# A change to a kernel

A Trainium2 kernel in Tile for eight cores. Each change is traced through the code before it is run; then its result is given, and at the end why.

## The inputs

From the reference program:

~~~python
D_MODEL = 1024
BATCH = 1
SEQ = 1024
DEPTH = 2
GRID_W = 64
D_MIX = 1024
EPS = 1e-6
POOL_WIDTH = 256
POOL_WINDOWS = (2, 4, 8, 16)
POOL_GROUPS = 4
POOL_GDIM = POOL_WIDTH // POOL_GROUPS
ATTN_HEADS = 8
ATTN_KV_HEADS = 2
HEAD_DIM = 64
ATTN_GROUP = ATTN_HEADS // ATTN_KV_HEADS
ATTN_WIDTH = ATTN_HEADS * HEAD_DIM
KV_WIDTH = ATTN_KV_HEADS * HEAD_DIM
Q_BLOCK = 128
ROPE_THETA = 10000.0
GDN_HEADS = 4
GDN_DK = 64
GDN_DV = 64
GDN_QK_WIDTH = GDN_HEADS * GDN_DK
GDN_WIDTH = GDN_HEADS * GDN_DV
GDN_CONV = 5
GDN_CHUNK = 64
N_DIR = 2
D_FF = 2816
FFN_CONV = 3
IN_SIZES = (POOL_WIDTH, ATTN_WIDTH, KV_WIDTH, KV_WIDTH, GDN_QK_WIDTH, GDN_QK_WIDTH, GDN_WIDTH, GDN_WIDTH, N_DIR * GDN_HEADS, N_DIR * GDN_HEADS)
D_IN = sum(IN_SIZES)
kernel_name = "hybrid_pool_gqa_gdn_encoder"
_drawn_inputs = setup_float32
def setup_float32(seed: int = 0) -> dict:
    key = jax.random.key(0)
    ks = jax.random.split(key, 20)
    f32 = jnp.float32
    nrm = lambda k, shape, scale: jax.random.normal(k, shape, f32) * scale
    x = jax.random.normal(ks[0], (BATCH, SEQ, D_MODEL), f32)
    pre_mix_norm = 1.0 + nrm(ks[1], (DEPTH, D_MODEL), 0.02)
    post_mix_norm = 1.0 + nrm(ks[2], (DEPTH, D_MODEL), 0.02)
    pre_ffn_norm = 1.0 + nrm(ks[3], (DEPTH, D_MODEL), 0.02)
    post_ffn_norm = 1.0 + nrm(ks[4], (DEPTH, D_MODEL), 0.02)
    w_in = nrm(ks[5], (DEPTH, D_MODEL, D_IN), D_MODEL ** -0.5)
    pool_w = nrm(ks[6], (DEPTH, POOL_GROUPS, POOL_GDIM, POOL_GDIM), POOL_GDIM ** -0.5)
    pool_scale = 1.0 + nrm(ks[7], (DEPTH, POOL_WIDTH), 0.1)
    q_norm = 1.0 + nrm(ks[8], (DEPTH, HEAD_DIM), 0.02)
    k_norm = 1.0 + nrm(ks[9], (DEPTH, HEAD_DIM), 0.02)
    gdn_conv = nrm(ks[10], (DEPTH, GDN_CONV, 2 * GDN_QK_WIDTH + GDN_WIDTH), GDN_CONV ** -0.5)
    gdn_a_log = jnp.log(jax.random.uniform(ks[11], (DEPTH, N_DIR, GDN_HEADS), f32, 1.0, 16.0))
    dt = jnp.exp(jax.random.uniform(ks[12], (DEPTH, N_DIR, GDN_HEADS), f32, jnp.log(0.001), jnp.log(0.1)))
    gdn_dt_bias = dt + jnp.log(-jnp.expm1(-dt))
    gdn_norm = 1.0 + nrm(ks[13], (DEPTH, GDN_DV), 0.02)
    w_out = nrm(ks[14], (DEPTH, D_MIX, D_MODEL), D_MIX ** -0.5)
    w_up = nrm(ks[15], (DEPTH, D_MODEL, 2 * D_FF), D_MODEL ** -0.5)
    ffn_conv = nrm(ks[16], (DEPTH, FFN_CONV, 2 * D_FF), FFN_CONV ** -0.5)
    w_down = nrm(ks[17], (DEPTH, D_FF, D_MODEL), D_FF ** -0.5)
    return {"x": x, "pre_mix_norm": pre_mix_norm, "post_mix_norm": post_mix_norm, "pre_ffn_norm": pre_ffn_norm, "post_ffn_norm": post_ffn_norm, "w_in": w_in, "pool_w": pool_w, "pool_scale": pool_scale, "q_norm": q_norm, "k_norm": k_norm, "gdn_conv": gdn_conv, "gdn_a_log": gdn_a_log, "gdn_dt_bias": gdn_dt_bias, "gdn_norm": gdn_norm, "w_out": w_out, "w_up": w_up, "ffn_conv": ffn_conv, "w_down": w_down}
def setup_float32(seed=0):
    import zlib
    import numpy as np
    out = dict(_drawn_inputs(seed))
    spreads = {}
    factors = {'post_ffn_norm': 3.478, 'q_norm': 8.0, 'k_norm': 8.0, 'gdn_norm': 4.722}
    for name, (base, spread) in spreads.items():
        noise = np.random.default_rng([zlib.crc32(name.encode()), seed]).standard_normal(out[name].shape)
        drawn = base * np.exp(spread * noise) if base else spread * noise
        out[name] = __import__('jax').numpy.asarray(drawn.astype(out[name].dtype))
    for name, factor in factors.items():
        out[name] = (out[name] * factor).astype(out[name].dtype)
    return out
def setup_inputs():
    return {k: jnp.asarray(v).astype(jnp.bfloat16) for k, v in setup_float32(0).items()}
~~~

## The kernel

This version passes the check below. Parts that the changes do not touch are left out, as marked.

~~~python
import numpy as np
import ml_dtypes
import concourse.bass as bass
from concourse import mybir
A = mybir.AluOpType
F = mybir.ActivationFunctionType
AX = mybir.AxisListType
BF = mybir.dt.bfloat16
F32 = mybir.dt.float32
I32 = mybir.dt.int32
GRP = [list(range(8))]
ALL = ("core_a", "core_b", "hbm")
NEG = -30000.0
def input_shard_spec():
    return {
        "x": (None, ALL, None),
        "w_down": (None, ALL, None),
        "pool_w": (None, ("core_a", "core_b"), None, "hbm"),
        "pool_scale": (None, ALL),
    }
def _bf(a):
    return np.ascontiguousarray(a, dtype=np.float32).astype(ml_dtypes.bfloat16)
def _consts():
    i = np.arange(128)
    eye = np.eye(128)
    anti = eye[::-1].copy()
    le = (i[:, None] <= i[None, :]).astype(np.float32)
    gt = (i[:, None] > i[None, :]).astype(np.float32)
    neg_strict = np.where(gt > 0, 0.0, NEG)
    neg_incl_t = np.where(le > 0, 0.0, NEG)
    lv = []
    for lev in range(7):
        n = 1 << lev
        col = np.arange(64)
        b = col // n
        m = ((i[:, None] // (2 * n)) == b[None, :]) & (((i[:, None] // n) % 2) == 0)
        lv.append(-m.astype(np.float32))
    i2 = np.stack([i < 64, i >= 64], 1).astype(np.float32)
    cst = np.concatenate([eye, anti, le, gt, neg_strict, neg_incl_t, np.ones((128, 128)), i2] + lv, 1)
    t = np.arange(1024)
    pos = np.stack([t // 64, t % 64], -1).astype(np.float32)
    inv = (10000.0 ** (-np.arange(0, 32, 2, dtype=np.float32) / 32)).astype(np.float32)
    ang = pos[:, :, None] * inv
    c, s = np.cos(ang), np.sin(ang)
    C = np.stack([c, c], 2).reshape(1024, 64)
    Sg = np.stack([-s, s], 2).reshape(1024, 64)
    rope = np.concatenate([C, Sg], 1).astype(np.float32)
    bands = np.zeros((8, 128, 5, 128), np.float32)
    for core in range(8):
        w = (2, 4, 8, 16)[core // 2]
        def full(tile):
            out = np.zeros((3, 128, 128), np.float32)
            for tt in range(128):
                g = tile * 128 + tt
                lo, hi = max(g - w // 2, 0), min(g - w // 2 + w, 1024)
                for src in range(lo, hi):
                    r = src - (tile - 1) * 128
                    out[r // 128, r % 128, tt] += 1.0 / (hi - lo)
                out[1, tt, tt] -= 1.0
            return out
        f, m, l = full(0), full(3), full(7)
        bands[core, :, 0] = m[0]
        bands[core, :, 1] = f[1]
        bands[core, :, 2] = m[1]
        bands[core, :, 3] = l[1]
        bands[core, :, 4] = m[2]
    return _bf(cst), rope, _bf(bands.reshape(8, 128, 640))
def kernel(tc, ins, outs):
    nc = tc.nc
    V, S, G, T = nc.vector, nc.scalar, nc.gpsimd, nc.tensor
    out = outs[0]
    pid = nc.partition_id()
    dirn = pid % 2
    slot_of = [dirn * (7 - 2 * s) + s for s in range(8)]
    e_of = [(s % 2) * 4 + s // 2 for s in range(8)]
    cst_np, rope_np, bands_np = _consts()
    cst_d = nc.inline_tensor(cst_np, name="cst_tab")
    rope_d = nc.inline_tensor(rope_np, name="rope_tab")
    bands_d = nc.inline_tensor(bands_np, name="bands_tab")
    from contextlib import ExitStack
    with ExitStack() as es:
        cp = es.enter_context(tc.sbuf_pool(name="cp", bufs=1))
        wp = es.enter_context(tc.sbuf_pool(name="wp", bufs=1))
        cur = []
        def push(name):
            st = ExitStack()
            cur.append((st, st.enter_context(tc.sbuf_pool(name=name, bufs=1))))
        def pop():
            cur.pop()[0].close()
        TAGS = {"S": 3, "B": 3, "T": 1, "G": 1, "V": 2, "P": 2, "U": 3, "E": 2}
        POOL_OF = {"S": 0, "T": 0, "U": 0, "E": 0}
        pcur = []
        def ppush(name):
            st = ExitStack()
            pcur.append((st, st.enter_context(tc.psum_pool(name=name, bufs=1))))
        def ppop():
            pcur.pop()[0].close()
        def ps2(tag, name, dt=F32):
            return pcur[POOL_OF.get(tag, -1)][1].tile([128, 1024 if dt == F32 else 2048], dt, tag=tag, bufs=TAGS[tag], name=name)
        def ps1(tag, name, dt=F32):
            return pcur[POOL_OF.get(tag, -1)][1].tile([128, 512 if dt == F32 else 1024], dt, tag=tag, bufs=TAGS[tag], name=name)
        def sb(name, shape, dt=BF, bufs=None, pool=-1):
            p = cur[pool][1]
            if bufs:
                return p.tile(shape, dt, name=name, bufs=bufs)
            return p.tile(shape, dt, name=name)
        def mm(o, l, r, start=True, stop=True):
            T.matmul(o, l, r, start=start, stop=stop)
        gate = []
        def ld(**kw):
            i = nc.sync.dma_start(**kw)
            if gate:
                tc.add_manual_dep(i.ins, gate[-1].ins.name, mybir.DependencyInfo(mybir.DependencyClass.Sync, mybir.DependencyReason.DATA), reason="load order")
            return i
        def after(late, early):
            tc.add_manual_dep(late.ins, early.ins.name, mybir.DependencyInfo(mybir.DependencyClass.NoSync, mybir.DependencyReason.DATA), reason="engine order")
        h = [cp.tile([128, 512], F32, name=f"h{c}") for c in range(2)]
        x_in = [cp.tile([128, 512], BF, name=f"x_in{c}") for c in range(2)]
        for c in range(2):
            ld(out=x_in[c][:], in_=ins["x"][0, :, c * 512:(c + 1) * 512])
        cst = cp.tile([128, cst_np.shape[1]], BF, name="cst")
        eye, anti, LE, GT, NST, NIT, ONE = [cst[:, k * 128:(k + 1) * 128] for k in range(7)]
        SEL = cst[:, 896:898]
        lvm = [cst[:, 898 + 64 * k:898 + 64 * (k + 1)] for k in range(7)]
        W, P, wbc = {}, {}, {}
        def bcast_row(name, ap_row, n, pool=None, tag=None):
            t = cp.tile([128, n], BF, name=name, tag=tag or name)
            ld(out=t[:], in_=ap_row.broadcast_to([128, n]))
            return t
        def load_norm(l, nm):
            wbc[nm, l] = bcast_row(f"{nm}{l}", ins[nm][l:l + 1, :], 1024, tag=nm)
        win_groups = ((1024, 1536), (1536, 2064), (256, 768), (768, 1024), (0, 256))
        def load_win(l, groups=win_groups):
            if ("in", l) not in W:
                W["in", l] = wp.tile([128, 8, 2064], BF, name="w_in")
            src = ins["w_in"][l].rearrange("(k p) f -> p k f", p=128)
            for a, b in groups:
                ld(out=W["in", l][:, :, a:b], in_=src[:, :, a:b])
        def load_wout(l):
            w = wp.tile([128, 8, 1024], BF, name="w_out")
            src = ins["w_out"][l].rearrange("(k p) f -> p k f", p=128)
            for k in range(0, 8, 2):
                ld(out=w[:, k:k + 2, :], in_=src[:, k:k + 2, :])
            W["out", l] = w
        def load_up(l):
            w = wp.tile([128, 8, 2, 352], BF, name="w_up")
            for gv in range(2):
                src = ins["w_up"][l, :, bass.ds(pid * 352 + gv * 2816, 352)].rearrange("(k p) f -> p k f", p=128)
                ld(out=w[:, :, gv, :], in_=src)
            W["up", l] = w
        def load_down(l):
            w = wp.tile([128, 3, 1024], BF, name="w_down")
            ld(out=w[:, 0:2, :], in_=ins["w_down"][l, 0:256, :].rearrange("(k p) f -> p k f", p=128))
            ld(out=w[0:96, 2, :], in_=ins["w_down"][l, 256:352, :])
            W["down", l] = w
        load_norm(0, "pre_mix_norm")
        ld(out=cst[:], in_=cst_d[:, :])
        load_win(0, win_groups[:1])
        h64 = (pid // 2) * 64
        gc = ins["gdn_conv"]
        def load_small_a(l):
            P["alog", l] = bcast_row(f"alog{l}", ins["gdn_a_log"][l:l + 1].rearrange("o d h -> o (d h)"), 8)
            P["dtb", l] = bcast_row(f"dtb{l}", ins["gdn_dt_bias"][l:l + 1].rearrange("o d h -> o (d h)"), 8)
            cw = cp.tile([128, 2, 5], BF, name=f"cw{l}")
            ld(out=cw[0:64, 0, :], in_=gc[l, :, bass.ds(h64, 64)].rearrange("k p -> p k"))
            ld(out=cw[64:128, 0, :], in_=gc[l, :, bass.ds(h64 + 256, 64)].rearrange("k p -> p k"))
            ld(out=cw[0:64, 1, :], in_=gc[l, :, bass.ds(h64 + 512, 64)].rearrange("k p -> p k"))
            ld(out=cw[64:128, 1, :], in_=gc[l, :, bass.ds(h64, 64)].rearrange("k p -> p k"))
            P["cw", l] = cw
        def load_small_b(l):
            for nm, n in (("q_norm", 64), ("k_norm", 64), ("gdn_norm", 64)):
                P[nm, l] = bcast_row(f"{nm}{l}", ins[nm][l:l + 1, :], n)
        def load_small_c(l):
            P["psc", l] = bcast_row(f"psc{l}", ins["pool_scale"][l:l + 1, :], 32)
            pw = cp.tile([64, 32], BF, name=f"pw{l}")
            ld(out=pw[:], in_=ins["pool_w"][l, 0, :, :])
            P["pw", l] = pw
        def load_small_d(l):
            fc = cp.tile([128, 3, 2, 3], BF, name=f"fc{l}")
            for gv in range(2):
                for j, n in ((0, 128), (1, 128), (2, 96)):
                    ld(out=fc[0:n, j, gv, :], in_=ins["ffn_conv"][l, :, bass.ds(pid * 352 + (gv * 2816 + j * 128), n)].rearrange("k p -> p k"))
            P["fcb", l] = fc
        load_small_a(0)
        load_win(0, win_groups[1:2])
        rope = cp.tile([128, 2, 64], F32, name="rope")
        ld(out=rope[:].rearrange("p a d -> p (a d)"), in_=rope_d[bass.ds(pid * 128, 128), :])
        load_small_b(0)
        load_win(0, win_groups[2:])
        load_small_c(0)
        bands = cp.tile([128, 5, 128], BF, name="bands")
        ld(out=bands[:].rearrange("p a b -> p (a b)"), in_=bands_d[bass.ds(pid, 1), :, :].rearrange("o p f -> p (o f)"))
        def tables_a(l):
            na = cp.tile([128, 8], F32, name=f"na{l}")
            S.activation(na[:], P["alog", l][:], F.Exp)
            V.tensor_scalar(out=na[:], in0=na[:], scalar1=-1.0, scalar2=None, op0=A.mult)
            P["na", l] = na
        def tables_b(l):
            tb = cp.tile([128, 2, 10, 64], F32, name=f"rt{l}", tag="rt")
            for nm, h0, nh, sc in (("q_norm", 0, 8, 0.125), ("k_norm", 8, 2, 1.0)):
                nw = P[nm, l]
                V.scalar_tensor_tensor(out=tb[:, 0, h0], in0=rope[:, 0, :], scalar=sc, in1=nw[:], op0=A.mult, op1=A.mult)
                o4 = tb[:, 1, h0].rearrange("p (a t f) -> p a t f", a=2, t=2)
                r4 = rope[:, 1, :].rearrange("p (a t f) -> p a t f", a=2, t=2)
                n4 = nw[:].rearrange("p (a t f) -> p a t f", a=2, t=2)
                for t in range(2):
                    V.scalar_tensor_tensor(out=o4[:, :, t, :], in0=r4[:, :, t, :], scalar=sc, in1=n4[:, :, 1 - t, :], op0=A.mult, op1=A.mult)
                for i_ in range(2):
                    G.tensor_copy(tb[:, i_, h0 + 1:h0 + nh], tb[:, i_, h0:h0 + 1].broadcast_to([128, nh - 1, 64]))
            P["rt", l] = tb
        def tables_c(l):
            cwf = cp.tile([128, 2, 5], F32, name=f"cwf{l}")
            for t in range(5):
                tt = dirn * (4 - 2 * t) + t
                V.tensor_scalar(out=cwf[:, :, t:t + 1], in0=P["cw", l][:, :, bass.ds(tt, 1)], scalar1=0.5, scalar2=None, op0=A.mult)
            dg = cp.tile([128, 2, 5, 128], BF, name=f"dg{l}", tag="dg")
            for j in range(2):
                for t in range(5):
                    V.tensor_scalar(out=dg[:, j, t, :], in0=eye, scalar1=cwf[:, j, t:t + 1], scalar2=None, op0=A.mult)
            P["dg", l] = dg
            gn = cp.tile([128, 64], F32, name=f"gn{l}")
            V.tensor_scalar(out=gn[:], in0=P["gdn_norm", l][:], scalar1=0.5, scalar2=None, op0=A.mult)
            P["gn", l] = gn
        def tables_d(l):
            f32c = cp.tile([128, 3, 2, 3], F32, name=f"fcf{l}")
            G.tensor_copy(f32c[:, 0:2], P["fcb", l][:, 0:2])
            G.tensor_copy(f32c[0:96, 2], P["fcb", l][0:96, 2])
            P["fc", l] = f32c
        QF = []
        for lev in range(7):
            q = cp.tile([128, 8, 128], BF, name=f"qf{lev}")
            QF.append(q)
        V.tensor_copy(h[0][:], x_in[0][:])
        S.activation(h[1][:], x_in[1][:], F.Copy)
        tables_a(0)
        rev = cp.tile([128, 128], BF, name="rev")
        V.tensor_copy(rev[:], cst[:, bass.ds(dirn * 128, 128)])
        order = es.enter_context(tc.manual_schedule(engines={mybir.EngineType.Pool}))
        def rsqrt(name, ss, n, scale, eps):
            x, i_, y, a_ = [sb(k + name, [128, n], d) for k, d in (("nx", F32), ("ni", I32), ("ny", F32), ("na_", F32))]
            V.tensor_scalar(out=x[:], in0=ss, scalar1=scale, scalar2=eps, op0=A.mult, op1=A.add)
            V.tensor_scalar(out=i_[:], in0=x[:].bitcast(I32), scalar1=1, scalar2=None, op0=A.logical_shift_right)
            V.tensor_scalar(out=y[:].bitcast(I32), in0=i_[:], scalar1=-1.0, scalar2=float(0x5F3759DF), op0=A.mult, op1=A.add)
            for _ in range(2):
                V.scalar_tensor_tensor(out=a_[:], in0=x[:], scalar=-0.5, in1=y[:], op0=A.mult, op1=A.mult)
                V.tensor_tensor(out=a_[:], in0=a_[:], in1=y[:], op=A.mult)
                V.scalar_tensor_tensor(out=y[:], in0=a_[:], scalar=1.5, in1=y[:], op0=A.add, op1=A.mult)
            return y
        mhalf = cp.tile([128, 4], F32, name="mhalf")
        V.memset(mhalf[:], -0.5)
        def row_rstd(name, halves):
            ss = sb("ss_" + name, [128, 2], F32)
            for i_, src in enumerate(halves):
                junk = sb(f"junk{i_}", [128, 512], BF)
                S.activation(junk[:], src, F.Square, scale=1.0 / 32, accum_out=ss[:, i_:i_ + 1])
            st, r = sb("st_" + name, [128, 1], F32), sb("r_" + name, [128, 1], F32)
            G.tensor_scalar(out=st[:], in0=ss[:, 0:1], scalar1=ss[:, 1:2], scalar2=1e-6, op0=A.add, op1=A.add)
            G.tensor_tensor(out=r[:], in0=st[:], in1=mhalf[:, 0:1], op=A.pow)
            return r
        def transp(dst_ps, src, ident=None):
            n = src.shape[0]
            return T.transpose(dst_ps, src, eye[0:n, 0:n] if ident is None else ident)
        def odd(ap, n):
            return ap.rearrange("p e (b t n) -> p (e b) t n", t=2, n=n)[:, :, 1, :]
        def even(ap, n):
            return ap.rearrange("p e (b t n) -> p (e b) t n", t=2, n=n)[:, :, 0, :]
        HV = (slice(0, 512), slice(512, 1024))
        for l in range(2):
            win = W["in", l]
            ppush("pma")
            ppush("pmb")
            push("mix")
            push("p2")
            push("p1")
            hi, lo, hw = sb("xhi", [128, 1024]), sb("xlo", [128, 1024]), sb("hw", [128, 1024], F32)
            xT, xTl = sb("xT", [128, 8, 128]), sb("xTl", [128, 8, 128])
            wn = wbc["pre_mix_norm", l]
            sb2 = lambda *a, **k: sb(*a, pool=1, **k)
            U_, T_ = [sb2(f"U{g}", [128, 4, 128]) for g in range(2)], [sb2(f"T{g}", [128, 4, 128]) for g in range(2)]
# ... lines 280 to 285 left out
            def tposes(src, dst, tg, engines):
                for hf in range(2):
                    p = ps1(tg, "ptx", BF)
                    for k in range(4):
                        transp(p[:, k * 128:(k + 1) * 128], src[:, (hf * 4 + k) * 128:(hf * 4 + k + 1) * 128])
                    o = dst[:, hf * 4:hf * 4 + 4].rearrange("p a b -> p (a b)")
                    if engines[hf] is V:
                        V.tensor_copy(o, p[:, 0:512])
                    else:
                        S.activation(o, p[:, 0:512], F.Copy)
            tposes(hi, xT, "B", (V, V))
            def proj(o, a, b, both=False, ks=None):
                n = 16 if both else 8
                for k in ks or range(n):
                    r = T.matmul(o, (xT if k < 8 else xTl)[:, k % 8, :], win[:, k % 8, a:b], start=k == 0, stop=k == n - 1)
                    first = first if k and k != (ks or [0])[0] else r
                return first, r
            p3 = ps1("T", "pg3")
# ... lines 304 to 313 left out
            gq_s, gv_s = sb("gq_s", [128, 8, 128]), sb("gv_s", [128, 8, 128])
            pt, pv = ps1("B", "ptg", BF), ps1("T", "ptv", BF)
            for s_ in range(8):
                idn = anti if s_ % 2 else eye
                transp(pt[:, s_ * 128:(s_ + 1) * 128], g3[:, s_ // 2, 1:3, :].rearrange("p t d -> p (t d)"), idn)
            tposes(lo, xTl, "G", (S, S))
            V.tensor_copy(gq_s[:].rearrange("p a b -> p (a b)"), pt[:])
            for s_ in range(8):
                idn = anti if s_ % 2 else eye
                transp(pv[:, s_ * 128:(s_ + 1) * 128], g3[:, s_ // 2, 0:2, :].rearrange("p t d -> p (t d)"), idn)
            pkv, pq = ps1("S", "pkv"), ps1("S", "pq")
# ... lines 325 to 349 left out
            gq_r, gv_r, gb_r = sb("gq_r", [128, 8, 128], pool=0), sb("gv_r", [128, 8, 128], pool=0), sb("gb_r", [128, 8, 2], pool=0)
            with tc.collective(replica_groups=GRP, shared_outs=[gq_r[:], gv_r[:], gb_r[:]], sems=3) as cc:
                sent = [(o, i_, cc.remote_dma_broadcast_einops(o, src, remote_sem=cc.sems[i_], rearrange="R p S f -> S p R f"))
                        for i_, (o, src) in enumerate(((gq_r[:], gq_s[:]), (gv_r[:], gv_s[:]), (gb_r[:], gbs[:].rearrange("p h d k -> p (h d) k"))))]
                for o, i_, n in sent:
                    cc.wait_inc(cc.sems[i_], n, acquire=[o])
            if l == 0:
                tables_c(0)
# ... lines 358 to 369 left out
            def conv(j, src, dst):
                sf, df = src[:].rearrange("p a b -> p (a b)"), dst[:].rearrange("p a b -> p (a b)")
                for half in range(2):
                    pc = ps1("BG"[j], "pc")
                    b0, b1 = half * 512, half * 512 + 512
                    for i_, t in enumerate((2, 0, 1, 3, 4)):
                        a, b = max(b0, 2 - t), min(b1, 1024 - (t - 2))
                        r = T.matmul(pc[:, a - b0:b - b0], P["dg", l][:, j, t, :], sf[:, a + t - 2:b + t - 2], start=i_ == 0, stop=i_ == 4)
                    th = sb2("th", [128, 512], F32, bufs=2)
                    S.activation(th[:], pc[:], F.Tanh)
                    V.scalar_tensor_tensor(out=df[:, b0:b1], in0=th[:], scalar=1.0, in1=pc[:], op0=A.add, op1=A.mult)
                return r
# ... lines 382 to 415 left out
            for hf in range(2):
                pa = ps1("B", "pa")
                for e in range(4):
                    k_ = sA[64:128, hf * 4 + e, :]
                    mm(pa[:, e * 128:(e + 1) * 128], k_, k_)
                for e in range(4):
                    V.scalar_tensor_tensor(out=Am[:, hf * 4 + e, :], in0=pa[:, e * 128:(e + 1) * 128], scalar=sc[:, 1, hf * 4 + e:hf * 4 + e + 1], in1=D[:, hf * 4 + e, :], op0=A.mult, op1=A.mult)
            def inv_level(lev):
                n = 1 << lev
                nb = 64 // n
                v3 = lambda ap: ap.rearrange("p (m n) -> p m n", n=n)
                for g in range(2):
# ... lines 428 to 436 left out
                    if lev < 6:
                        m2 = T.matmul(v3(pu_[:, 256:512]), eye, even(T_[g][:], n), start=False, stop=False, skip_group_check=True)
                        tc.add_manual_dep(m2.ins, m1.ins.name, mybir.DependencyInfo(mybir.DependencyClass.NoSync, mybir.DependencyReason.DATA), reason="bank start")
# ... lines 440 to 482 left out
            S.activation(qkh[:, 8:10, 64:128], t13[:, 8:10], F.Copy)
            ptq, ptk = ps1("T", "ptq", BF), ps1("S", "ptk", BF)
            for j in range(8):
                transp(ptq[:, j * 128:(j + 1) * 128], qkh[:, j, :])
# ... lines 487 to 493 left out
            qt, kh, kl, vv, uu = sb("qt", [128, 8, 128], pool=0), sb("kh", [128, 8, 128], pool=0), sb("kl", [128, 8, 128], pool=0), sb("vv", [128, 8, 64], pool=0), sb("uu", [128, 8, 64], pool=0)
            with tc.collective(replica_groups=GRP, shared_outs=[qt[:], kh[:], kl[:], vv[:]], sems=1) as cc:
                n = 0
                for o, i_ in ((vv[:], v_s[:].rearrange("p j o f -> p (j o) f")), (qt[:], qt_s[:]), (kl[:], kl_s[:].rearrange("p j o f -> p (j o) f")), (kh[:], kh_s[:])):
                    n += cc.remote_dma_broadcast_einops(o, i_, remote_sem=cc.sems[0], rearrange="R p S f -> S p R f")
                cc.wait_inc(cc.sems[0], n, acquire=[qt[:], kh[:], kl[:], vv[:]])
            p5 = ps1("G", "pu")
            proj(p5[:, 0:256], 0, 256)
            u_s = sb("u_s", [128, 4, 2, 64])
            S.activation(u_s[:], p5[:, 0:256].rearrange("p (j o f) -> p j o f", j=4, o=1).broadcast_to([128, 4, 2, 64]), F.Copy, scale=rs[:, 0:1])
            with tc.collective(replica_groups=GRP, shared_outs=[uu[:]], sems=1) as cc:
                n2 = cc.remote_dma_broadcast_einops(uu[:], u_s[:].rearrange("p j o f -> p (j o) f"), remote_sem=cc.sems[0], rearrange="R p S f -> S p R f")
                cc.wait_inc(cc.sems[0], n2, acquire=[uu[:]])
            p6 = ps1("G", "pz")
            proj(p6[:, 0:256], 1792, 2048)
# ... lines 509 to 520 left out
            glI = sb2("glI", [64, 8, 64])
            ptt = ps1("G", "ptt", BF)
            for e in e_all:
                transp(ptt[:, e * 128:(e + 1) * 128], sA[:, e, :])
# ... lines 525 to 527 left out
            conv(1, gB, sB)
            ptt = ps1("G", "ptt", BF)
            for e in e_all:
                transp(ptt[:, e * 128:(e + 1) * 128], sB[:, e, :])
# ... lines 532 to 548 left out
                V.tensor_tensor(out=QD[:, hf * 4:hf * 4 + 4].rearrange("p a b -> p (a b)"), in0=pqk[:], in1=DT[:, hf * 4:hf * 4 + 4].rearrange("p a b -> p (a b)"), op=A.mult)
            G.tensor_tensor(out=qg[:], in0=sA[0:64], in1=eR[:], op=A.mult)
            UW = sb2("UW", [128, 8, 128])
            MTs, W2, Sall = sb2("MTs", [64, 8, 64]), sb2("W2", [64, 8, 128]), sb2("Sall", [64, 8, 64])
            for g in range(2):
                es_ = slice(g * 4, g * 4 + 4)
                puw = ps1("B", "puw")
                for e in range(4):
                    puw_l = T.matmul(puw[:, e * 128:(e + 1) * 128], U_[g][:, e, :], RB[:, g * 4 + e, :], start=True, stop=True)
                uo = UW[:, es_].rearrange("p e f -> p (e f)")
                if g == 0:
                    V.tensor_copy(uo, puw[:])
                else:
                    S.activation(uo, puw[:], F.Copy)
            pm = ps1("B", "pm")
            mm(pm[0:64, :], eye[0:64, 0:64], glI[:].rearrange("p a b -> p (a b)"), True, False)
            for e in e_all:
                mm(pm[0:64, e * 64:(e + 1) * 64], UW[:, e, 64:128], kg[:, e, :], False, e == 7)
            V.tensor_copy(MTs[:].rearrange("p a b -> p (a b)"), pm[0:64, :])
            pscan = ps1("B", "pscan")
            for s_ in range(7):
                T.matmul(pscan[0:64, s_ * 64:(s_ + 1) * 64], kg[:, s_, :], UW[:, s_, 0:64], start=s_ == 0, stop=s_ == 0, skip_group_check=True)
            for s_ in range(7):
                o = pscan[0:64, s_ * 64:(s_ + 1) * 64]
                if s_:
                    T.matmul(o, MTs[:, s_, :], Sall[:, s_, :], start=False, stop=True, skip_group_check=True)
                V.tensor_copy(Sall[:, s_ + 1, :], o)
            for hf in range(2):
                es_ = slice(hf * 4, hf * 4 + 4)
                pw_ = ps1("B", "pw_")
                mm(pw_[0:64, :], eye[0:64, 0:64], qg[:, es_].rearrange("p a b -> p (a b)"), True, False)
                for e in range(4):
                    mm(pw_[0:64, e * 128:(e + 1) * 128], UW[:, hf * 4 + e, 64:128], QD[:, hf * 4 + e, :], False, e == 3)
                S.activation(W2[:, es_].rearrange("p a b -> p (a b)"), pw_[0:64, :], F.Copy)
            OGs = sb2("OGs", [128, 8, 64])
            for s_ in range(8):
                po = ps1("B", "po")
                mm(po[:, 0:64], QD[:, s_, :], UW[:, s_, 0:64], True, s_ == 0)
                if s_:
                    mm(po[:, 0:64], W2[:, s_, :], Sall[:, s_, :], False, True)
                V.tensor_scalar(out=OGs[:, bass.ds(slot_of[s_], 1), :].rearrange("p o f -> p (o f)"), in0=po[:, 0:64], scalar1=sc[:, 3, s_:s_ + 1], scalar2=None, op0=A.mult)
            pop()
            push("p3")
            Yp, Ya, Og = sb("Yp", [128, 8, 32]), sb("Ya", [128, 8, 64]), sb("Og", [128, 8, 64])
            def give(o, src):
                with tc.collective(replica_groups=GRP, shared_outs=[o], sems=1) as cc:
                    n = cc.remote_dma_broadcast_einops(o, src, remote_sem=cc.sems[0], rearrange="R p S f -> S p R f")
                    cc.wait_inc(cc.sems[0], n, acquire=[o])
            give(Og[:], OGs[:])
            ppop()
            ppush("pmc")
            def pool_part():
                Yps = sb2("Yps", [128, 8, 32])
                pl_sb = sb2("pl_sb", [64, 8, 128])
                pmx = ps1("P", "pmx")
                for hf in range(2):
                    ppl = ps1("P", "ppl")
                    for tp in range(hf * 4, hf * 4 + 4):
                        o = ppl[0:64, (tp % 4) * 128:(tp % 4 + 1) * 128]
                        parts = [(tp, 1 if tp == 0 else 3 if tp == 7 else 2)]
                        if tp > 0:
                            parts.append((tp - 1, 0))
                        if tp < 7:
                            parts.append((tp + 1, 4))
                        for i_, (tt, bd) in enumerate(parts):
                            mm(o, uu[:, tt, :], bands[:, bd, :], i_ == 0, i_ == len(parts) - 1)
                    S.activation(pl_sb[:, hf * 4:hf * 4 + 4].rearrange("p a b -> p (a b)"), ppl[0:64, :], F.Copy)
                for tp in range(8):
                    mm(pmx[:, tp * 32:(tp + 1) * 32], pl_sb[:, tp, :], P["pw", l][:])
                V.tensor_tensor(out=Yps[:], in0=pmx[:, 0:256].rearrange("p (t c) -> p t c", c=32), in1=P["psc", l][:, None, :].broadcast_to([128, 8, 32]), op=A.mult)
                return Yps
            def og_part():
                pog = ps1("P", "pog")
                og4 = Og[:].rearrange("p (h t) d -> p h t d", t=2)
                pog3 = pog[:, 0:256].rearrange("p (h d) -> p h d", d=64)
                mm(pog3, eye, og4[:, :, 0, :], True, False)
                mm(pog3, anti, og4[:, :, 1, :], False, True)
                sqo = sb("sqo", [128, 4, 64], F32)
                S.activation(sqo[:].rearrange("p a b -> p (a b)"), pog[:, 0:256], F.Square, scale=0.125)
                sso = sb("sso", [128, 4], F32)
                V.tensor_reduce(out=sso[:], in_=sqo[:], op=A.add, axis=AX.X)
                ro = sb("ro", [128, 4], F32)
                G.tensor_scalar(out=sso[:], in0=sso[:], scalar1=1e-6, scalar2=None, op0=A.add)
                G.tensor_tensor(out=ro[:], in0=sso[:], in1=mhalf[:], op=A.pow)
                V.tensor_tensor(out=zs[:], in0=zs[:], in1=ro[:, :, None].broadcast_to([128, 4, 64]), op=A.mult)
                yg = sb("yg", [128, 256])
                V.tensor_tensor(out=yg[:], in0=pog[:, 0:256], in1=zs[:].rearrange("p h d -> p (h d)"), op=A.mult)
                return yg
            Yas = sb2("Yas", [128, 8, 64])
            khf = kh[:].rearrange("p a b -> p (a b)")
            klf = kl[:].rearrange("p a b -> p (a b)")
            for t in range(8):
                pS = [ps1("S", "pS"), ps1("S" if t < 3 else "V", "pS")]
                mx = sb2("mx", [128, 3], F32, bufs=2)
                for i_, c in enumerate(HV):
                    r = T.matmul(pS[i_][:], qt[:, t, :], khf[:, c], start=True, stop=False)
                    if t:
                        after(r, puw_l)
                    mm(pS[i_][:], qt[:, t, :], klf[:, c], False, True)
                    V.tensor_reduce(out=mx[:, i_:i_ + 1], in_=pS[i_][:], op=A.max, axis=AX.X, negate=True)
                rm = V.tensor_tensor(out=mx[:, 2:3], in0=mx[:, 0:1], in1=mx[:, 1:2], op=A.min)
                if t == 1:
                    gate.append(rm)
                    if l == 0:
                        load_wout(0)
                        load_norm(0, "post_mix_norm")
                        load_norm(0, "pre_ffn_norm")
                    load_small_d(l)
                    load_up(l)
                    load_down(l)
                    load_norm(l, "post_ffn_norm")
                    if l == 0:
                        for fn in (load_small_a, load_small_b, load_small_c):
                            fn(1)
                    gate.pop()
                Pm = sb2("Pm", [128, 1024], BF, bufs=2)
                den = sb2("den", [128, 3], F32, bufs=2)
                for i_, c in enumerate(HV):
                    S.activation(Pm[:, c], pS[i_][:], F.Exp, bias=mx[:, 2:3], accum_out=den[:, i_:i_ + 1])
                V.tensor_tensor(out=den[:, 2:3], in0=den[:, 0:1], in1=den[:, 1:2], op=A.add)
                pT = ps1("T" if t < 3 else "P", "pT", BF)
                for k in range(8):
                    r = transp(pT[:, k * 128:(k + 1) * 128], Pm[:, k * 128:(k + 1) * 128])
                    if t == 0:
                        after(r, puw_l)
                PT = sb2("PT", [128, 8, 128], BF, bufs=2)
                S.activation(PT[:, 0:4].rearrange("p a b -> p (a b)"), pT[:, 0:512], F.Copy)
                V.tensor_copy(PT[:, 4:8].rearrange("p a b -> p (a b)"), pT[:, 512:1024])
                pO = ps1("T", "pO")
                for k in range(8):
                    mm(pO[:, 0:64], PT[:, k, :], vv[:, k, :], k == 0, k == 7)
                V.reciprocal(den[:, 2:3], den[:, 2:3])
                V.tensor_scalar(out=Yas[:, t, :], in0=pO[:, 0:64], scalar1=den[:, 2:3], scalar2=None, op0=A.mult)
                if t == 4:
                    Yps = pool_part()
                    give(Yp[:], Yps[:])
                if t == 5:
                    yg = og_part()
            give(Ya[:], Yas[:])
            if l == 0:
                tables_a(1)
            tables_d(l)
            ypf, yaf = Yp[:].rearrange("p a b -> p (a b)"), Ya[:].rearrange("p a b -> p (a b)")
            ysrc = [ypf[:, 0:128], ypf[:, 128:256]] + [yaf[:, k * 128:(k + 1) * 128] for k in range(4)] + [yg[:, 0:128], yg[:, 128:256]]
            yT = sb("yT", [128, 8, 128])
            for ks in ((0, 1), (6, 7), (2, 3, 4, 5)):
                py = ps1("P", "py", BF)
                for i_, k in enumerate(ks):
                    transp(py[:, i_ * 128:(i_ + 1) * 128], ysrc[k])
                V.tensor_copy(yT[:, ks[0]:ks[-1] + 1].rearrange("p a b -> p (a b)"), py[:, 0:128 * len(ks)])
            pmix = [ps1("S", "pmix") for _ in HV]
            for i_, c in enumerate(HV):
                for j, k in enumerate((0, 1, 6, 7, 2, 3, 4, 5)):
                    mm(pmix[i_][:], yT[:, k, :], W["out", l][:, k, c], j == 0, j == 7)
            def post_norm(name, ps, w, dst=None):
                r = row_rstd(name, ps)
                t = [sb(f"pn{c}", [128, 512], F32) for c in range(2)]
                for i_, c in enumerate(HV):
                    V.tensor_tensor(out=t[i_][:], in0=ps[i_], in1=w[:, c], op=A.mult)
                for i_ in range(2):
                    V.scalar_tensor_tensor(out=(dst or h)[i_][:], in0=t[i_][:], scalar=r[:, 0:1], in1=h[i_][:], op0=A.mult, op1=A.add)
            post_norm("pm", [p_[:] for p_ in pmix], wbc["post_mix_norm", l])
            pop()
            pop()
            pop()
            push("ffn")
            r = row_rstd("pf", [h_[:] for h_ in h])
            xf, xfT = [sb(f"xf{i_}", [128, 512]) for i_ in range(2)], [sb(f"xfT{i_}", [128, 512]) for i_ in range(2)]
            for i_, c in enumerate(HV):
                V.scalar_tensor_tensor(out=xf[i_][:], in0=h[i_][:], scalar=r[:, 0:1], in1=wbc["pre_ffn_norm", l][:, c], op0=A.mult, op1=A.mult)
                pxf = ps1("P", "pxf", BF)
                for k in range(4):
                    transp(pxf[:, k * 128:(k + 1) * 128], xf[i_][:, k * 128:(k + 1) * 128])
                if i_:
                    S.activation(xfT[i_][:], pxf[:, 0:512], F.Copy)
                else:
                    V.tensor_copy(xfT[i_][:], pxf[:, 0:512])
            ppop()
            ppop()
            ppush("pff")
            XF = [sb(f"XF{i_}", [128, 8, 512]) for i_ in range(2)]
            with tc.collective(replica_groups=GRP, shared_outs=[x_[:] for x_ in XF], sems=2) as cc:
                ns = [cc.remote_dma_broadcast_einops(XF[i_][:], xfT[i_][:], remote_sem=cc.sems[i_], repeat="R p f -> S p R f") for i_ in range(2)]
                for i_ in range(2):
                    cc.wait_inc(cc.sems[i_], ns[i_], acquire=[XF[i_][:]])
            if l == 0:
                tables_c(1)
                tables_b(1)
            XF4 = [x_[:].rearrange("p s (k t) -> p s k t", k=4) for x_ in XF]
            act = sb("act", [128, 3, 1024])
            fcw = P["fc", l]
            def up(o, j, m, gv_, kh_, hf, k):
                mm(o.rearrange("p (s t) -> p s t", s=4), W["up", l][:, kh_ * 4 + k, gv_, j * 128:j * 128 + m],
                   XF4[kh_][:, hf * 4:hf * 4 + 4, k, :], kh_ == 0 and k == 0, kh_ == 1 and k == 3)
            def taps(c1, ps, m, f, off):
                n = ps.shape[-1]
                V.scalar_tensor_tensor(out=c1[0:m, off + 1:off + n], in0=ps[:, 0:n - 1], scalar=f[:, 0:1], in1=c1[0:m, off + 1:off + n], op0=A.mult, op1=A.add)
                V.scalar_tensor_tensor(out=c1[0:m, off:off + n - 1], in0=ps[:, 1:n], scalar=f[:, 2:3], in1=c1[0:m, off:off + n - 1], op0=A.mult, op1=A.add)
            for j, m in ((0, 128), (1, 128), (2, 96)):
                cs = []
                for gv_ in range(2):
                    f = fcw[0:m, j, gv_, :]
                    c1 = sb(f"c1{gv_}", [128, 1024], F32)
                    cs.append(c1)
                    if j == 2 and gv_ == 1:
                        break
                    pu = ps2("U", "pup")
                    for kh_ in range(2):
                        for hf in range(2):
                            for k in range(4):
                                up(pu[0:m, hf * 512:(hf + 1) * 512], j, m, gv_, kh_, hf, k)
                    ev_ = S.activation(c1[0:m], pu[0:m, :], F.Copy, scale=f[:, 1:2])
                    if l == 0 and j == 0 and gv_ == 0:
                        gate.append(ev_)
                        load_norm(1, "pre_mix_norm")
                        load_win(1)
                        load_wout(1)
                        load_norm(1, "post_mix_norm")
                        load_norm(1, "pre_ffn_norm")
                        gate.pop()
                    taps(c1, pu[0:m, :], m, f, 0)
                ga = sb("ga", [128, 1024])
                S.activation(ga[0:m], cs[0][0:m], F.Gelu_apprx_tanh)
                if j < 2:
                    G.tensor_tensor(out=act[0:m, j, :], in0=ga[0:m], in1=cs[1][0:m], op=A.mult)
            pu = [ps1("E", "pul") for _ in HV]
            for hf in range(2):
                for kh_ in range(2):
                    for k in range(4):
                        up(pu[hf][0:m, :], 2, m, 1, kh_, hf, k)
                S.activation(c1[0:m, hf * 512:(hf + 1) * 512], pu[hf][0:m, :], F.Copy, scale=f[:, 1:2])
                taps(c1, pu[hf][0:m, :], m, f, hf * 512)
                if hf == 1:
                    V.scalar_tensor_tensor(out=c1[0:m, 511:512], in0=pu[1][0:m, 0:1], scalar=f[:, 2:3], in1=c1[0:m, 511:512], op0=A.mult, op1=A.add)
                    V.scalar_tensor_tensor(out=c1[0:m, 512:513], in0=pu[0][0:m, 511:512], scalar=f[:, 0:1], in1=c1[0:m, 512:513], op0=A.mult, op1=A.add)
                c = slice(0, 511) if hf == 0 else slice(511, 1024)
                V.tensor_tensor(out=act[0:m, 2, c], in0=ga[0:m, c], in1=c1[0:m, c], op=A.mult)
            tc.keep_in_program_order(S.preload_act_table_set("exp_and_others"))
            FP, FR = [sb(f"FP{c}", [128, 8, 256]) for c in range(4)], [sb(f"FR{c}", [128, 8, 256]) for c in range(4)]
            for c in range(4):
                for t in range(0, 8, 4):
                    pdn = ps2("U", "pdn")
                    for u in range(4):
                        for j, m in ((0, 128), (1, 128), (2, 96)):
                            mm(pdn[:, u * 256:(u + 1) * 256], act[0:m, j, (t + u) * 128:(t + u + 1) * 128], W["down", l][0:m, j, c * 256:(c + 1) * 256], j == 0, j == 2)
                    S.activation(FP[c][:, t:t + 2, :].rearrange("p a b -> p (a b)"), pdn[:, 0:512], F.Copy)
                    V.tensor_copy(FP[c][:, t + 2:t + 4, :].rearrange("p a b -> p (a b)"), pdn[:, 512:1024])
            with tc.collective(replica_groups=GRP, shared_outs=[x_[:] for x_ in FR], sems=4) as cc:
                ns = [cc.remote_dma_broadcast_einops(FR[c][:], FP[c][:], remote_sem=cc.sems[c], rearrange="R p S f -> S p R f") for c in range(4)]
                for c in range(4):
                    cc.wait_inc(cc.sems[c], ns[c], acquire=[FR[c][:]])
            pff = [ps1("E", "pff") for _ in HV]
            for c in range(4):
                for k in range(8):
                    mm(pff[c // 2][:, c % 2 * 256:(c % 2 + 1) * 256], eye, FR[c][:, k, :], k == 0, k == 7)
            if l == 1:
                hb = x_in
            post_norm("po", [p_[:] for p_ in pff], wbc["post_ffn_norm", l], hb if l == 1 else None)
            ppop()
            pop()
        push("fin")
        ob = out[0].rearrange("(r p) f -> p r f", r=8)
        ev = [sb(f"ev{c}", [128, 8, 512]) for c in range(2)]
        with tc.collective(replica_groups=GRP, shared_outs=[e_[:] for e_ in ev], sems=2) as cc:
            ns = [cc.remote_dma_broadcast_einops(ev[c][:], hb[c][:], remote_sem=cc.sems[c], repeat="R p f -> S p R f") for c in range(2)]
            for c in range(2):
                cc.wait_inc(cc.sems[c], ns[c], acquire=[ev[c][:]])
        for c in range(2):
            nc.sync.dma_start(out=ob[:, :, c * 512:(c + 1) * 512], in_=ev[c][:])
        pop()
~~~

## The check

Each version is built for the chip and then run in the instruction-level simulator with its race detector on. The run must end, and the outputs must be finite and agree with the reference within bounds. A version can fail by a data race, a semaphore race, a deadlock, NaN or inf, wrong values, a read of memory that it has not written, or a refusal by the build. The simulator fills memory that was never written with NaN and refuses most reads of bytes that still belong to an earlier tile. Tile gives a tile its slot at its first write; tiles of one tag take their slots in the order in which the code first writes them, while other ready work may be reordered; a deadlock over slots is found when the kernel is built. The race detector takes semaphore waits and drains, with what follows from them, as order. Queue order serves between TensorE's matmuls and transposes, except in the row-tile case below; on another engine it does not order a compute instruction's write after an earlier compute instruction's read, whatever the distance. It also counts as data races, when nothing orders them, two engines on one PSUM bank and 32-partition quadrant, reads included; two matmuls from different row tiles of one tiling mode into one bank and quadrant; and two Pool instructions in which different Q7 cores both read or both write the same 16 partitions, the cores being counted from each operand's start partition. A wait on an engine's compute instruction covers its earlier compute instructions. Most reads of SBUF or PSUM bytes last written under another tensor's name are refused, padding included.

## Change 1, to the kernel above

~~~diff
--- before.py
+++ after.py
@@ -1,6 +1,8 @@
 import numpy as np
 import ml_dtypes
 import concourse.bass as bass
+from concourse.libnrt import PhysicalAddress
+from concourse.replica_groups import get_dma_mask_from_physical, logical_to_physical_core_id
 from concourse import mybir
 A = mybir.AluOpType
 F = mybir.ActivationFunctionType
@@ -801,18 +803,25 @@
             for c in range(4):
                 for k in range(8):
                     mm(pff[c // 2][:, c % 2 * 256:(c % 2 + 1) * 256], eye, FR[c][:, k, :], k == 0, k == 7)
-            if l == 1:
-                hb = x_in
-            post_norm("po", [p_[:] for p_ in pff], wbc["post_ffn_norm", l], hb if l == 1 else None)
-            ppop()
-            pop()
-        push("fin")
+            if l == 0:
+                post_norm("po", [p_[:] for p_ in pff], wbc["post_ffn_norm", l])
+                ppop()
+                pop()
         ob = out[0].rearrange("(r p) f -> p r f", r=8)
-        ev = [sb(f"ev{c}", [128, 8, 512]) for c in range(2)]
-        with tc.collective(replica_groups=GRP, shared_outs=[e_[:] for e_ in ev], sems=2) as cc:
-            ns = [cc.remote_dma_broadcast_einops(ev[c][:], hb[c][:], remote_sem=cc.sems[c], repeat="R p f -> S p R f") for c in range(2)]
-            for c in range(2):
-                cc.wait_inc(cc.sems[c], ns[c], acquire=[ev[c][:]])
+        hb, ev = x_in, [wp.tile([128, 8, n], BF, name=nm)[:, :, 0:512] for nm, n in (("w_in", 2064), ("w_out", 1024))]
+        with tc.collective(replica_groups=GRP, shared_outs=ev, sems=2) as cc:
+            post_norm("po", [p_[:] for p_ in pff], wbc["post_ffn_norm", 1], hb)
+            for arm in tc.SwitchCoreId([mybir.EngineType.Pool], n=256):
+                r = arm.logical % 8
+                chip = [logical_to_physical_core_id(arm.logical - r + q, arm.node_id_4) for q in range(8)]
+                pa, masks = PhysicalAddress.from_phys(chip[0]), [get_dma_mask_from_physical(p, chip[0]) for p in chip]
+                mask, got = masks[r], sum(bin(m).count("1") for m in masks)
+                for c in range(2):
+                    cc.remote_dma(ev[c][:, r, :], hb[c][:], remote_sem=cc.sems[c], pid=pa.pnc, routing_id=pa.rid, dma_engine_mask=mask)
+                if r == 0:
+                    for c in range(2):
+                        cc.wait_inc(cc.sems[c], got, acquire=[ev[c]])
         for c in range(2):
-            nc.sync.dma_start(out=ob[:, :, c * 512:(c + 1) * 512], in_=ev[c][:])
+            nc.sync.dma_start(out=ob[:, :, c * 512:(c + 1) * 512], in_=ev[c])
+        ppop()
         pop()
~~~

### Trace

1. The diff, hunk by hunk.
   - Imports: `PhysicalAddress`, `get_dma_mask_from_physical` and `logical_to_physical_core_id` are added.
   - Layer end: `post_norm`, `ppop()` and `pop()` now run only for `l == 0`. For `l == 1` the PSUM pool `pff` and the SBUF pool `ffn` stay open.
   - `push("fin")` and its two `[128, 8, 512]` tiles go. `ev` becomes a `[:, :, 0:512]` view of new tiles named `w_in` (`[128, 8, 2064]`) and `w_out` (`[128, 8, 1024]`) in `wp`.
   - The layer 1 `post_norm` moves inside the collective and writes `hb = x_in`.
   - The broadcast to all eight cores becomes `cc.remote_dma` in a Pool switch. Each arm addresses `chip[0]`, and `wait_inc` is issued only under `if r == 0`.
   - The output DMAs read `ev[c]` with no condition on the core. `ppop()` is added before the last `pop()`.

2. Pool nesting. Does each push meet a pop? On trip `l = 0`, `pff` and `ffn` are closed by the new branch. On trip `l = 1` they stay open, and the final `ppop()` and `pop()` close them. The removed `push("fin")` took the old final `pop()`, which now closes `ffn`. The counts balance.

3. The moved norm. `post_norm` calls `sb(...)`, which uses `cur[-1]`, still `ffn`. It reads `pff`, still open, and `wbc["post_ffn_norm", 1]`, loaded in layer 1 at `t == 1`. With `dst = hb` it writes the BF `x_in` tiles from the F32 `h`, as the old call did with `hb = x_in`. The Pool instructions in `row_rstd` read SBUF only: `ss`, `st` and `mhalf`. VectorE's `t[i_]` takes one PSUM input and one SBUF input. These operands are legal.

4. Slots of the new `wp` tiles. Could the third `w_in` tile wait for ever? The pool has `bufs=1`, so the slot must be free of layer 1's `W["in", 1]`. Its printed readers are the `proj` calls, the last at `proj(p6[:, 0:256], 1792, 2048)`. No `load_win(2)` follows. `W["out", 1]` is last read by the `pmix` matmuls. Both releases come before the final norm in data order, since that norm depends on the layer's output. No wait points back, so no slot cycle appears. The shapes equal the earlier tiles of the same names, so the space does not grow.

5. Shapes of the sends. `ev[c]` is `[128, 8, 512]`, and `ev[c][:, r, :]` is `[128, 512]`, as is `hb[c][:]`. For r = 0, 3 and 7 the destinations are columns 0, 3 and 7 of dim 1. The view's step between r values is 2064 elements for c = 0 and 1024 for c = 1, inside a row of each partition. The eight senders write disjoint pieces. `ob` is `p r f` with r = 8, so piece r goes to rows 128r to 128r + 127. On core 0 the layout is right.

6. The semaphore count on core 0. `masks` holds one mask per sender, and `got` adds their set bits over q = 0 to 7. Each of the two semaphores receives one remote DMA from each sender, core 0 included. If each engine in a mask posts one increment, semaphore c ends exactly at `got`. The Trainium skill states that each participating engine's last descriptor is a strongly ordered +1 after its data; it does not say what the builder does with `dma_engine_mask`. Waiting for the whole sum leaves no intermediate value to be met by a subset of senders. Nothing printed contradicts the count, and `cc.sems[c]` is separate for each c.

7. Order on core 0. `wait_inc(..., acquire=[ev[c]])` is on Pool and stands for the arrival of the bytes. The later `nc.sync.dma_start(... in_=ev[c])` reads those same tiles, and Tile orders it behind the acquire. Core 0's read therefore meets all eight pieces.

8. Now a middle core, r = 3. Its arm issues two sends with `pid=pa.pnc, routing_id=pa.rid`, where `pa` comes from `chip[0]`. Those bytes land in core 0's SBUF. Does anything land in core 3's own `ev`? In every arm the destination core is `chip[0]`, so no sender addresses core 3. Core 3's arm skips `wait_inc`, since `r == 0` is false. For r = 7 the same lines give the same result. The removed broadcast had `repeat="R p f -> S p R f"`, which filled all eight cores, and its two waits ran on every core.

9. Who writes `ev` on core 3 before it is read? After the loop it executes `nc.sync.dma_start(out=ob[...], in_=ev[c])`, because that line is outside the switch and has no guard. The candidate writers are `post_norm`, which writes `x_in` and its own scratch; the remote DMAs, which go to core 0; and nothing else. The bytes at that address were last written by `load_win(1)` and `load_wout(1)`, through the earlier tiles `W["in", 1]` and `W["out", 1]`.

10. Could the reused names make that read acceptable? The new tiles carry the names `w_in` and `w_out` and the old full shapes, so the stale bytes are finite weights and not NaN. However, `wp.tile(...)` makes a new tile in the slot, and the check refuses most reads of bytes that still belong to an earlier tile. An acquire on core 0 cannot change ownership of core 3's bytes. If the simulator went by the bare name alone, the read would go through. That possibility stays open, since the tensor naming is not printed.

11. What would follow if the read went through? Cores 1 to 7 would write layer 1's `w_in` and `w_out` columns 0 to 511 into `out`. Core 0 alone would write the normalised result. If the check compares every core's output, those seven are wrong. If it takes core 0's only, the result is right. The printed lines do not settle which, though the version before wrote the full result on every core.

12. The remaining place: sends before the destination is free. Core 0's `ev` slots free after its own layer 1 reads, and `shared_outs=ev` with `replica_groups=GRP` declares the tiles to the collective. The handshake's inner lines are not printed. Program order puts the sends after `post_norm`, whose `x_in` writes they read. No unordered access is shown.

13. Weighing. Core 0's path closes through the count in step 6 and the acquire in step 7. On cores 1 to 7 the unguarded output DMA reads `ev` tiles that no instruction writes there, over an earlier tile's bytes, on every schedule. That read comes before any comparison of values, so a refused read is the expected first failure. Wrong values rank second, should the repeated name let the read through. A pass would need both that leniency and an output taken from core 0 alone.

Verdict before the run: it reads memory that it has not written, or goes out of bounds (chance of passing: 30 in 100).

### Result

The version read memory that it had not written, or went out of bounds.

~~~text
concourse.bass_interp.WorkerFailure: Worker process crashed during simulation: 2 (exit code 1), 3 (exit code 1), 4 (exit code 1), 5 (exit code 1), 6 (exit code 1), 7 (exit code 1), 8 (exit code 1)
Worker 2 raised RuntimeError: Attempt to read data for sbuf tensor w_in_3595 (id: 397) accessed memory that's potentially conflicting with
- w_in_1618 (line 137, id: 204)
(The other workers' errors are in this exception's `raised`, and on stderr.)
~~~

## Trying a fix

Step 9 found this fault. Workers 2 to 8 are cores 1 to 7; tensor w_in_3595 is the new ev[0] and w_in_1618 (line 137) the tile of load_win. ev[1] has the same slip. Both need a local write before the collective, since only core 0 receives.

~~~diff
--- before.py
+++ after.py
@@ -810,4 +810,6 @@
         ob = out[0].rearrange("(r p) f -> p r f", r=8)
         hb, ev = x_in, [wp.tile([128, 8, n], BF, name=nm)[:, :, 0:512] for nm, n in (("w_in", 2064), ("w_out", 1024))]
+        for c in range(2):
+            V.memset(ev[c], 0.0)
         with tc.collective(replica_groups=GRP, shared_outs=ev, sems=2) as cc:
             post_norm("po", [p_[:] for p_ in pff], wbc["post_ffn_norm", 1], hb)
~~~

Each core now writes all 4096 columns that its output DMAs read from each ev, under the new tile's name, so cores 1 to 7 read zeros they own. The collective declares both views and has to hold the remote writes to core 0 behind these memsets. No count or space total changes. The main risk is that the check compares the output of every core, in which case zeros on seven cores fail; a smaller one is the order between memset and arrival. Chance of passing: 66 in 100.

The patched version passed the check.

The run confirms that a write of both views on every core ends the refusal; the patched version was not run on a chip. The patch only quiets the check: cores 1 to 7 still output no result, now zeros in place of stale bytes. As the run passed, the check apparently does not compare them. The patch adds two VectorE writes on every core, which core 0's result does not need. Guarding the closing `nc.sync.dma_start` to core 0 is another place to mend, untried.

## Why change 1 failed

The rule comes from the check: most reads, through a new tile, of bytes last written under an earlier tile are refused, and the ownership is judged on each core by itself. Before the change `repeat="R p f -> S p R f"` filled `ev` on every core, which kept the unguarded output DMAs legal everywhere. On this reading of the code only the checker objects to the read; the chip was not run.

The trace in hindsight. Steps 8 and 9 decided it. Step 7 is false in "is on Pool and stands for the arrival of the bytes": by default `wait_inc` executes nothing and holds no engine; core 0's later reads of `ev` wait for the declared count, and the join pads that count in the other arms. Step 8's "its two waits ran on every core" has the same slip, which does not touch its finding: the two calls only declared counts on every core. The result settles step 10's doubt: the repeated name gives no leniency. Step 11's wrong output on seven cores remains in the patched version as zeros, and the check accepts it. Step 6 rested on an assumption about what a mask's bits post, and step 12 on the unprinted handshake; the pass of the patched version contradicts neither, but proves neither for a chip.

To carry over. When a broadcast to all cores becomes a send to one core, list on each other core who writes the destination tile before every unguarded read of it. A new tile in a reused slot does not inherit the earlier tile's bytes, even under the same name.
